# A change to a kernel

A Trainium2 kernel in Tile. Each change is traced through the code before it is run; then its result is given, and at the end why.

## The inputs

From the reference program:

~~~python
D_MODEL = 2048
BATCH = 1
SEQ = 256
DEPTH = 2
MIX_WIDTH = D_MODEL
DN_HEADS = 8
DN_HEAD_DIM = (MIX_WIDTH // 2) // DN_HEADS
DN_WIDTH = DN_HEADS * DN_HEAD_DIM
CONV_K = 4
CHUNK = 64
AT_HEAD_DIM = 64
AT_Q_HEADS = (MIX_WIDTH - DN_WIDTH) // AT_HEAD_DIM
AT_KV_HEADS = 2
AT_WIDTH = AT_Q_HEADS * AT_HEAD_DIM
AT_KV_WIDTH = AT_KV_HEADS * AT_HEAD_DIM
WINDOW = 128
ROPE_THETA = 10000.0
COL_SIZES = (3 * DN_WIDTH, DN_WIDTH, DN_HEADS, DN_HEADS, AT_WIDTH, AT_KV_WIDTH, AT_KV_WIDTH)
IN_COLS = 3 * DN_WIDTH + DN_WIDTH + 2 * DN_HEADS + AT_WIDTH + 2 * AT_KV_WIDTH
FFN_DIM = ((8 * D_MODEL + 3 * 256 - 1) // (3 * 256)) * 256
N_MOD = 6
EPS = 1e-6
kernel_name = "hybrid_deltanet_swa_sink_adaln_block"
_drawn_inputs = setup_inputs
def setup_inputs(seed: int = 0) -> dict:
    key = jax.random.key(seed)
    ks = jax.random.split(key, 20)
    f32 = jnp.float32
    nrm = lambda k, shp, s: jax.random.normal(k, shp, f32) * s
    return {
        "x": nrm(ks[0], (BATCH, SEQ, D_MODEL), 1.0),
        "c": nrm(ks[1], (BATCH, D_MODEL), 1.0),
        "ln_mix": 1.0 + nrm(ks[2], (DEPTH, D_MODEL), 0.02),
        "ln_ffn": 1.0 + nrm(ks[3], (DEPTH, D_MODEL), 0.02),
        "w_ada": nrm(ks[4], (DEPTH, D_MODEL, N_MOD * D_MODEL), D_MODEL ** -0.5),
        "b_ada": nrm(ks[5], (DEPTH, N_MOD * D_MODEL), 0.02),
        "w_in": nrm(ks[6], (DEPTH, D_MODEL, IN_COLS), D_MODEL ** -0.5),
        "dn_conv_w": nrm(ks[7], (DEPTH, CONV_K, 3 * DN_WIDTH), CONV_K ** -0.5),
        "dn_a_log": jnp.log(jax.random.uniform(ks[8], (DEPTH, DN_HEADS), f32, 1.0, 16.0)),
        "dn_dt_bias": jnp.log(jnp.expm1(jax.random.uniform(ks[9], (DEPTH, DN_HEADS), f32, 0.001, 0.1))),
        "dn_norm_w": 1.0 + nrm(ks[10], (DEPTH, DN_HEAD_DIM), 0.02),
        "attn_sinks": nrm(ks[11], (DEPTH, AT_Q_HEADS), 0.5),
        "w_out": nrm(ks[12], (DEPTH, MIX_WIDTH, D_MODEL), MIX_WIDTH ** -0.5),
        "w_gate_up": nrm(ks[13], (DEPTH, D_MODEL, 2 * FFN_DIM), D_MODEL ** -0.5),
        "w_down": nrm(ks[14], (DEPTH, FFN_DIM, D_MODEL), FFN_DIM ** -0.5),
        "ln_final": 1.0 + nrm(ks[15], (D_MODEL,), 0.02),
    }
def setup_inputs(seed=0):
    import zlib
    import numpy as np
    out = dict(_drawn_inputs(seed))
    spreads = {}
    factors = {'ln_mix': 3.748,
     'ln_ffn': 3.098,
     'dn_norm_w': 6.136,
     'attn_sinks': 42.515,
     'ln_final': 7.824}
    for name, (base, spread) in spreads.items():
        noise = np.random.default_rng([zlib.crc32(name.encode()), seed]).standard_normal(out[name].shape)
        drawn = base * np.exp(spread * noise) if base else spread * noise
        out[name] = __import__('jax').numpy.asarray(drawn.astype(out[name].dtype))
    for name, factor in factors.items():
        out[name] = (out[name] * factor).astype(out[name].dtype)
    return out
~~~

## The kernel

This version passes the check below. Parts that the changes do not touch are left out, as marked.

~~~python
import numpy as np
import concourse.bass as bass
import concourse.tile as tile
from concourse import mybir
F32 = mybir.dt.float32
F32R = mybir.dt.float32r
AF = mybir.ActivationFunctionType
ALU = mybir.AluOpType
PSUM = bass.MemoryType.PSUM
D, T, L, H, NH, FT = 2048, 256, 2, 8, 16, 44
# ... lines 11 to 17 stand in the diff
    def add(self, name, n):
        self.at[name] = (self.n, n)
        self.n += n
CONST = Cols()
# ... lines 22 to 26 left out
PAR = Cols()
# ... lines 28 to 31 left out
def constants():
# ... lines 33 to 43 left out
    out["id16"] = p % 16 == np.arange(16)[None, :]
    out["nid16"] = -1.0 * out["id16"]
# ... lines 46 to 51 stand in the diff
        self.nc, self.floor, self.end, self.count = nc, 0, 0, 0
# ... lines 53 to 59 stand in the diff
            n *= d
        if e == "tensor":
            m = out.shape[0]
# ... lines 63 to 67 left out
        self.clock[e] = t
        self.end = max(self.end, t)
# ... lines 70 to 77 left out
            return f(*a, **k)
        return call
# ... lines 80 to 100 stand in the diff
        return self.nc.clock["tensor"]
    def run(self, phase):
        nc = self.nc
        for item in sorted(self.live, key=lambda it: it[2]):
            if item[1] != phase or item[2] > self.now():
                continue
            nc.floor = nc.end = item[2]
            n = nc.count
            try:
                item[1] = next(item[0])
            except StopIteration:
                self.live.remove(item)
# ... lines 113 to 182 stand in the diff
        tc.tile_pool(name="ps", bufs=1, space=PSUM) as ps,
        tc.manual_schedule(),
    ):
        b = Build(nc, sb, ps)
        S = Steps(nc)
        pr = b.t("par", [128, PAR.n])
        cn = b.t("con", [128, CONST.n])
# ... lines 190 to 201 stand in the diff
        def C(name):
            a, n = CONST.at[name]
            return cn[:, a : a + n]
        ident, triX, ls = C("ident"), C("triX"), C("ls")
        tri, ones = triX[:, 0:128], triX[:, 128:256]
        one = ones[:, 0:1]
        half_c = b.t("halfc", [128, 2, 2])
        nc.vector.memset(half_c[:, 0, :], 0.5)
# ... lines 210 to 268 stand in the diff
                        out=w, in0=w, in1=ci, scale=1.0, scalar=0.0, op0=ALU.mult, op1=ALU.add, accum_out=pi
                    )
                else:
# ... lines 272 to 354 stand in the diff
            yield V_
            nc.vector.tensor_tensor(out=a[:, 1, :], in0=src, in1=a[:, 0, :].bitcast(F32), op=ALU.subtract)
            outs[at] = a
        def power(out, in_, which):
            nc.gpsimd.tensor_tensor(out=out, in0=in_, in1=half_c[:, which, :], op=ALU.pow)
        sums = {}
        def square_in(key, k):
            sq = b.t("th", [128, T], bufs=2)
            nc.scalar.activation(out=sq, in_=x[:, k, :], func=AF.Square)
            yield V_
            if k == 0:
                sums[key] = b.t("sacc", [128, T], bufs=1)
                nc.vector.tensor_copy(out=sums[key], in_=sq)
            else:
                nc.vector.tensor_tensor(out=sums[key], in0=sums[key], in1=sq, op=ALU.add)
        def rms(key):
            s = sums[key]
# ... lines 372 to 379 stand in the diff
            nc.vector.tensor_tensor(
                out=dg, in0=ident.unsqueeze(1).to_broadcast([128, 2, 128]),
                in1=r.unsqueeze(2).to_broadcast([128, 2, 128]), op=ALU.mult,
# ... lines 383 to 397 stand in the diff
                ys = []
                def scaled(k):
                    y = b.t("cv", [128, T], bufs=4)
# ... lines 401 to 405 left out
                for k in range(KT):
# ... lines 407 to 409 left out
                    s1 = M(l, sh, k, k + 1)
# ... lines 411 to 417 left out
        def add_x(q, gt, k, key=None):
# ... lines 419 to 421 left out
            if key:
                yield V_
                yield from square_in(key, k)
# ... lines 425 to 431 stand in the diff
                q = b.small()
                for k in range(KT):
                    at = slice(tb * 128, (tb + 1) * 128)
# ... lines 435 to 439 left out
                lo = b.t("balo", [128, 16], bufs=1)
# ... lines 441 to 446 left out
            na = b.t("nega", [128, 8], bufs=1)
# ... lines 448 to 470 left out
            for tb in range(2):
# ... lines 472 to 477 stand in the diff
                nc.scalar.copy(out=xs[i * 32 : i * 32 + 32, :], in_=q[(i ^ 1) * 32 : (i ^ 1) * 32 + 32, :])
# ... lines 479 to 481 left out
            nc.vector.tensor_tensor(out=y, in0=q, in1=C("cos"), op=ALU.mult)
# ... lines 483 to 490 stand in the diff
            yield from rope(qk, res)
            k = res[0]
            yield P_
            v = b.t("av", [128, 2, 128], bufs=1)
# ... lines 495 to 500 stand in the diff
                kk = b.t("ak", [128, T], bufs=2)
                for hh in range(2):
                    nc.scalar.copy(out=kk[hh * 64 : hh * 64 + 64, :], in_=k[n * 64 : n * 64 + 64, :])
                kks.append(kk)
            nc.vector.tensor_copy(out=v.rearrange("p a c -> p (a c)"), in_=q[:, 0:256])
            ns = b.t("nsink", [128, 16], bufs=2)
            nc.vector.tensor_scalar(out=ns, in0=P(f"sink{l}"), scalar1=-1.0, scalar2=None, op0=ALU.mult)
            got += kks + [v, ns]
        SPANS = ((0, 0, 128), (1, 128, 384))
        def attention(l, j, q, kv, outs):
# ... lines 511 to 520 left out
            for lo, hi, k0, k1 in ((0, 128, 0, 128), (128, 384, 0, 256)):
                for hh in range(2):
                    at = slice(hh * 64, hh * 64 + 64)
# ... lines 524 to 587 left out
            got = [None]
            yield from split_act(qo[:, 0:T], got, 0)
            outs[j] = got[0]
        def twice_silu(out, y):
            th = b.t("th", [128, T], bufs=2)
            nc.scalar.activation(out=th, in_=y, func=AF.Tanh, scale=0.5)
            yield V_
# ... lines 595 to 600 stand in the diff
            for d in (1, 2, 3):
                nc.vector.scalar_tensor_tensor(
                    out=y[:, d:], in0=q[:, : T - d], scalar=cw[:, 3 - d : 4 - d], in1=y[:, d:], op0=ALU.mult, op1=ALU.add
                )
                if d == 2:
# ... lines 606 to 611 stand in the diff
            yield from twice_silu(z, q)
            st["z"] = z
        def pairs(ap, s):
# ... lines 615 to 617 left out
        def delta(l, h, st, outs):
            while len(st["bg"]) < 2:
# ... lines 620 to 627 stand in the diff
            nc.tensor.matmul(qe[:, 128:256], ones, gt[:, 256:384], start=False, stop=True)
            nc.tensor.matmul(qe[:, 256:384], ls, gt[:, 256:384], start=True, stop=True)
# ... lines 630 to 642 left out
            kq = st["kq"]
# ... lines 644 to 692 left out
            nc.tensor.matmul(q, C("same"), R.rearrange("p c k -> p (c k)"), start=True, stop=True)
            qk = q.rearrange("p (a c k) -> p a c k", a=2, c=16)
# ... lines 695 to 720 left out
            vT, qv = st["v"], b.small()
# ... lines 722 to 736 left out
            nc.vector.tensor_tensor(
                out=pairs(y16, 16)[:, :, 0, :], in0=q[:, 0:128].rearrange("p (m b) -> p m b", b=16),
                in1=C("m16").unsqueeze(2).to_broadcast([128, 8, 16]), op=ALU.mult,
            )
            V = b.t("V", [128, 2, 128], bufs=2)
            for tb in range(2):
# ... lines 743 to 748 stand in the diff
            q = b.small()
            for blk in range(2):
                bs = slice(blk * 128, blk * 128 + 128)
                nc.tensor.matmul(
                    q[:, 128 + blk * 64 : 192 + blk * 64], U[:, bs], pairs(y16[:, bs], 16)[:, :, 0, :], start=True, stop=True
                )
                nc.tensor.matmul(
                    q[:, blk * 64 : blk * 64 + 64], y16[:, bs], pairs(U[:, bs], 16)[:, :, 1, :], start=True, stop=True
# ... lines 757 to 762 stand in the diff
                    out=w, in0=w, in1=q[:, c0 : c0 + 128].rearrange("p (m b) -> p m b", b=16), op=ALU.add
# ... lines 764 to 768 left out
            tiles = [(blk, j, slice(64 * j, 64 * j + 32), slice(64 * j + 32, 64 * j + 64)) for blk in range(2) for j in range(2)]
# ... lines 770 to 794 left out
            ra, rb = slice(0, 64), slice(64, 128)
# ... lines 796 to 824 left out
            q2 = b.small()
# ... lines 826 to 865 left out
        def swiglu(qg, qu, mids, f):
# ... lines 867 to 872 left out
            yield from split_act(md, mids, f)
        nw = []
        for l in range(L):
# ... lines 876 to 917 stand in the diff
                S.add(add_x(gemm(at_out), M(l, 2), k))
            for k in range(KT):
                S.add(add_x(gemm(dn_out), M(l, 2), k, f"f{l}"))
            ada.through(l, 3)
            hs, make = normed(f"f{l}", P(f"ln_ffn{l}"), l, 3, 4)
            for nb in range(NB):
                mids = [None] * NF
                if nb == 0:
                    qs = gemm_quad(make)
                    for f in range(2):
                        S.add(swiglu(*qs[2 * f : 2 * f + 2], mids, f))
                for f in range(0 if nb else 2, NF):
                    S.add(swiglu(gemm(hs), gemm(hs), mids, f))
                if nb == 0:
                    ada.through(l, 5)
# ... lines 933 to 943 stand in the diff
    a = {k: np.asarray(v) for k, v in inputs.items()}
    cc = np.ascontiguousarray
    def col(v):
        return v.reshape(-1, 128).T
    def row(v):
        return np.broadcast_to(v[None, :], (128, v.size))
    pars = {"ln_final": col(a["ln_final"])}
    for l in range(L):
# ... lines 952 to 954 left out
        pars[f"norm_w{l}"] = a["dn_norm_w"][l][:, None]
# ... lines 956 to 969 stand in the diff
        "w_ba": cc(w_in[..., 4096:4112].transpose(0, 2, 1, 3)),
        "w_ada": cc(a["w_ada"].reshape(L, D, 6, KT, 128).transpose(0, 2, 3, 4, 1)),
        "w_out": cc(
# ... lines 973 to 980 left out
    args = [nc.dram_tensor(n, v.shape, mybir.dt.from_np(v.dtype), kind="ExternalInput").ap() for n, v in ins.items()]
    args.append(nc.dram_tensor("out", (128, KT, T), F32, kind="ExternalOutput").ap())
# ... lines 983 to 987 left out
~~~

## The check

Each version is built for the chip and then run in the instruction-level simulator with its race detector on. The run must end, and the outputs must be finite and agree with the reference within bounds. A version can fail by a data race, a semaphore race, a deadlock, NaN or inf, wrong values, a read of memory that it has not written, or a refusal by the build. The simulator fills memory that was never written with NaN and refuses most reads of bytes that still belong to an earlier tile. Tile gives a tile its slot at its first write; tiles of one tag take their slots in the order in which the code first writes them, while other ready work may be reordered; a deadlock over slots is found when the kernel is built.

## Change 1, to the kernel above

~~~diff
--- before.py
+++ after.py
@@ -11,7 +11,13 @@
 KT = D // 128
 NF, NB = 11, 4
 EPS = 1e-6
+NACT = 31
 NEG = -1e30
+KINDS = ("aq", "k", "q", "v", "z")
+JOBS = [("ak", 0), ("av", 0)] + [(kind, h) for h in range(H) for kind in KINDS]
+EARLY = [(kind, h) for kind, h in JOBS if kind in ("ak", "av", "aq", "k", "q") or (kind == "v" and h < 2)]
+TILES = EARLY + [job for job in JOBS if job not in EARLY]
+GROUPS = ((0, 2), (2, 4), (4, 8), (8, 12), (12, 16))
 class Cols:
     def __init__(self):
         self.n, self.at = 0, {}
@@ -46,6 +52,7 @@
     n = np.arange(8)[None, :] % 4
     out["m16"] = -1.0 * ((p // 32 == n) & (p // 16 % 2 == 1))
     return np.concatenate([np.asarray(out[k], np.float32) for k in CONST.at], 1)
+P_, V_ = "P", "V"
 class Timed:
     PRICE = {"vector": (65, 1.05), "scalar": (120, 0.83), "gpsimd": (100, 2.2)}
     def __init__(self, nc):
@@ -53,7 +60,14 @@
         self.clock = {e: 0 for e in ("tensor", "vector", "scalar", "gpsimd")}
         for e in self.clock:
             setattr(self, e, Engine(self, e))
-        self.sync = nc.sync
+        self.loads = 0
+    def dma(self, out, in_, after=0):
+        n = 4
+        for d in out.shape:
+            n *= d
+        self.loads = max(self.loads, self.clock["tensor"], after) + n / 350
+        self.nc.sync.dma_start(out=out, in_=in_)
+        return self.loads + 2000
     def price(self, e, op, out, lhs):
         n = 1
         for d in out.shape[1:]:
@@ -80,21 +94,27 @@
 class Build:
     def __init__(self, nc, sb, ps):
         self.nc, self.sb, self.ps = nc, sb, ps
+        self.free = {"cv": 4}
         self.k = 0
     def t(self, tag, shape, dt=F32, bufs=None):
         self.k += 1
         return self.sb.tile(shape, dt, tag=tag, name=f"{tag}_{self.k}", bufs=bufs)
+    def take(self, tag):
+        while not self.free[tag]:
+            yield V_
+        self.free[tag] -= 1
+    def give(self, tag):
+        self.free[tag] += 1
     def big(self):
         self.k += 1
         return self.ps.tile([128, 512], F32, tag="pm", name=f"pm_{self.k}", bufs=3)
     def small(self):
         self.k += 1
         return self.ps.tile([128, 512], F32, tag="psm", name=f"psm_{self.k}", bufs=5)
-P_, V_ = "P", "V"
 class Steps:
     HOP = 200
     def __init__(self, nc):
-        self.nc, self.live = nc, []
+        self.nc, self.live, self.pump = nc, [], lambda: None
     def add(self, gen):
         self.live.append([gen, V_, self.nc.clock["tensor"] + self.HOP])
     def now(self):
@@ -113,70 +133,87 @@
             if nc.count > n:
                 item[2] = nc.end + self.HOP
         nc.floor = 0
-    def tick(self, between=None):
+    def tick(self):
         self.run(P_)
-        if between:
-            between()
+        self.pump()
         self.run(V_)
     def wait(self):
         n = self.nc.count
         self.tick()
         if self.nc.count == n:
-            later = [it[2] for it in self.live if it[2] > self.now()]
-            self.nc.clock["tensor"] = min(later) if later else self.now() + 100
+            self.nc.clock["tensor"] = min([it[2] for it in self.live if it[2] > self.now()] + [self.now() + 200])
     def drain(self):
         while self.live:
             self.wait()
 class Weights:
-    AHEAD, SPLIT = 6, 2
+    AHEAD, SPLIT, BUFS = 6, 4, 4
     def __init__(self, b):
-        self.b, self.units, self.got = b, [], {}
-        self.loaded = self.used = 0
+        self.b, self.nc = b, b.nc
+        self.units, self.parts, self.marks = [], [], {}
+        self.loaded = self.nsplit = self.p = 0
+        self.tiles, self.freed, self.ready, self.cur = {}, {}, {}, []
     def add(self, src, n):
+        u = len(self.units)
         self.units.append((src, n))
+        self.parts += [(u, lo, min(n, lo + 4)) for lo in range(0, n, 4)]
+    def mark(self, name):
+        self.marks[name] = len(self.units)
     def tile(self, src):
         for u in range(2):
             self.add(src[:, u * 1024 : u * 1024 + 1024], 8)
-    def quad(self, srcs):
-        srcs = list(srcs)
-        for u in range(2):
-            for src in srcs:
-                self.add(src[:, u * 1024 : u * 1024 + 1024], 8)
+    def across(self, src, lo, hi):
+        self.add(src[:, :, lo * 128 : hi * 128].rearrange("i p c -> p i c"), src.shape[0] * (hi - lo))
+    def quad(self, pairs):
+        for lo in range(0, KT, 4):
+            for src in pairs:
+                self.across(src, lo, lo + 4)
+    def unit(self):
+        return self.parts[min(self.p, len(self.parts) - 1)][0]
     def load(self, upto):
-        b = self.b
-        while self.loaded < min(upto, len(self.units)):
-            src, n = self.units[self.loaded]
-            w = b.t("w", [128, 1024], bufs=4)
-            b.nc.sync.dma_start(out=w[:, : n * 128], in_=src)
-            self.got[self.loaded] = [w, []]
+        while self.loaded < min(upto, len(self.units), self.loaded - len(self.tiles) + self.BUFS):
+            u = self.loaded
+            src, n = self.units[u]
+            w = self.b.t("w", [128, 1024], bufs=self.BUFS)
+            to = w[:, : n * 128]
+            if len(src.shape) == 3:
+                to = to.rearrange("p (i c) -> p i c", i=src.shape[1])
+            self.tiles[u] = (w, self.nc.dma(to, src, self.freed.get(u - self.BUFS, 0)))
             self.loaded += 1
-    def split(self, u, part):
-        if u >= len(self.units):
-            return
-        self.load(u + 1)
-        b, n = self.b, self.units[u][1]
-        w, parts = self.got[u]
-        if len(parts) > part:
-            return
-        lo, hi = 4 * part, min(n, 4 * part + 4)
-        if hi <= lo:
-            return
-        wh = b.t("wh", [128, 4, 128], F32R, bufs=8)
-        wl = b.t("wl", [128, 4, 128], F32R, bufs=8)
-        wv = w[:, lo * 128 : hi * 128].rearrange("p (k c) -> p k c", c=128)
-        b.nc.end = 0
-        b.nc.scalar.copy(out=wh[:, : hi - lo, :], in_=wv)
-        b.nc.floor = b.nc.end
-        b.nc.vector.tensor_tensor(
-            out=wl[:, : hi - lo, :], in0=wv, in1=wh[:, : hi - lo, :].bitcast(F32), op=ALU.subtract
-        )
-        b.nc.floor = 0
-        parts.append((wh, wl, b.nc.end))
-    def pair(self, u, k):
-        wh, wl, ready = self.got[u][1][k // 4]
-        self.b.nc.floor = ready
-        return wh[:, k % 4, :], wl[:, k % 4, :]
-def trunk(tc, xT, bada, crow, par, con, w_in, w_ba, w_ada, w_out, w_gu, w_dn, out):
+    def split(self, upto, force=True):
+        nc, b = self.nc, self.b
+        while self.nsplit < min(upto, len(self.parts)):
+            u, lo, hi = self.parts[self.nsplit]
+            if not force and (u >= self.loaded or self.tiles[u][1] > nc.clock["tensor"]):
+                return
+            self.load(u + 1)
+            w, arrival = self.tiles[u]
+            wh = b.t("wh", [128, 4, 128], F32R, bufs=8)
+            wl = b.t("wl", [128, 4, 128], F32R, bufs=8)
+            wv = w[:, lo * 128 : hi * 128].rearrange("p (k c) -> p k c", c=128)
+            nc.floor, nc.end = arrival, 0
+            nc.scalar.copy(out=wh[:, : hi - lo, :], in_=wv)
+            nc.floor = nc.end
+            nc.vector.tensor_tensor(
+                out=wl[:, : hi - lo, :], in0=wv, in1=wh[:, : hi - lo, :].bitcast(F32), op=ALU.subtract
+            )
+            nc.floor = 0
+            self.ready[self.nsplit] = [(wh[:, i, :], wl[:, i, :], nc.end) for i in range(hi - lo)]
+            self.nsplit += 1
+            if hi == self.units[u][1]:
+                self.tiles.pop(u)
+                self.freed[u] = nc.end
+    def here(self):
+        u = self.unit()
+        return self.cur or self.p in self.ready or (u < self.loaded and self.tiles[u][1] <= self.nc.clock["tensor"])
+    def part(self):
+        self.split(self.p + 1)
+        self.p += 1
+        return self.ready.pop(self.p - 1)
+    def block(self):
+        if not self.cur:
+            self.cur = self.part()
+        return self.cur.pop(0)
+def trunk(tc, xT, bada, c, par, con, w_in, w_ba, w_ada, w_out, w_gu, w_dn, out):
     nc = Timed(tc.nc)
     with (
         tc.tile_pool(name="sb", bufs=1) as sb,
@@ -190,12 +227,14 @@
         x = b.t("x", [128, KT, T])
         cs = b.t("cs", [128, D])
         mod = b.t("mod", [128, L, 96])
-        nc.sync.dma_start(out=cs, in_=crow)
-        nc.sync.dma_start(out=mod, in_=bada)
-        nc.sync.dma_start(out=pr, in_=par)
-        nc.sync.dma_start(out=x[:, 0:8, :], in_=xT[:, 0:8, :])
-        nc.sync.dma_start(out=x[:, 8:16, :], in_=xT[:, 8:16, :])
-        nc.sync.dma_start(out=cn, in_=con)
+        def wide(a):
+            return CONST.at[a][0]
+        nc.gpsimd.memset(cs[0:32, :], 0.0)
+        nc.dma(mod, bada)
+        nc.dma(pr, par)
+        nc.dma(cs[0:1, :], c)
+        nc.dma(cn[:, : wide("ls")], con[:, : wide("ls")])
+        x_at = [nc.dma(x[:, lo : lo + 4, :], xT[:, lo : lo + 4, :]) for lo in range(0, KT, 4)]
         def P(name, lo=0, hi=None):
             a, n = PAR.at[name]
             return pr[:, a + lo : a + (n if hi is None else hi)]
@@ -210,59 +249,72 @@
         nc.vector.memset(half_c[:, 1, :], -0.5)
         W = Weights(b)
         for l in range(L):
-            W.quad(w_in[l, i] for i in range(4))
-            for i in range(4, 42):
-                W.tile(w_in[l, i])
+            if l == 0:
+                for lo, hi in GROUPS[:-1]:
+                    n = 8 // (hi - lo)
+                    for i in range(0, len(EARLY), n):
+                        W.across(w_in[0, i : i + n], lo, hi)
+            W.mark(f"mix{l}")
+            if l > 0:
+                W.quad([w_in[l, 0:2], w_in[l, 2:4]])
+            for job in JOBS[4:] if l else JOBS:
+                src = w_in[l, TILES.index(job)]
+                if l == 0 and job in EARLY:
+                    W.add(src[:, GROUPS[-1][0] * 128 :], KT - GROUPS[-1][0])
+                else:
+                    W.tile(src)
+            W.mark(f"out{l}")
             for half in range(2):
                 for c in range(KT):
                     W.add(w_out[l, half, c // 2][:, (c % 2) * 1024 : (c % 2) * 1024 + 1024], 8)
-            W.quad(w_gu[l, f, g] for f in range(2) for g in range(2))
+            W.mark(f"ffn{l}")
+            W.quad([w_gu[l, f] for f in range(2)])
             for nb in range(NB):
                 for f in range(2 if nb == 0 else 0, NF):
                     for g in range(2):
                         W.tile(w_gu[l, nb * NF + f, g])
+                if nb == 0:
+                    W.mark(f"down{l}")
                 for k in range(KT):
                     W.add(w_dn[l, nb, k][:, 0:768], 6)
                     W.add(w_dn[l, nb, k][:, 768:1408], 5)
-        per_layer = len(W.units) // L
-        for i in range(4):
-            cv = cs[:, i * 512 : i * 512 + 512]
-            th = b.t("kq", [128, 512], bufs=2)
-            nc.scalar.activation(out=th, in_=cv, func=AF.Tanh, scale=0.5)
-            nc.vector.tensor_scalar(out=th, in0=th, scalar1=0.5, scalar2=0.5, op0=ALU.mult, op1=ALU.add)
-            nc.vector.tensor_tensor(out=cv, in0=th, in1=cv, op=ALU.mult)
+        W.mark("end")
         class Ada:
+            BUFS = 3
             def __init__(self):
-                self.todo = [
-                    (l, m, k, i) for l in range(L) for m in (1, 0, 2, 4, 3, 5) for k in range(KT) for i in range(2)
+                self.todo = [(0, m, k, i) for k in range(KT) for m in (1, 0) for i in range(2)]
+                self.todo += [
+                    (l, m, k, i) for l in range(L) for m in (1, 0, 2, 4, 3, 5)[2 if l == 0 else 0 :] for k in range(KT)
+                    for i in range(2)
                 ]
                 self.pos = {it: n for n, it in enumerate(self.todo)}
-                self.nload = self.ndone = 0
-                self.tiles = {}
-                e = lambda l, u: l * per_layer + u - 8
-                self.due = [
-                    (64, 0), (160, e(0, 116)), (192, e(0, 160)), (304, e(1, 0)), (352, e(1, 116)), (384, e(1, 160))
+                self.nload = self.nstart = self.ndone = self.force = 0
+                self.tiles, self.sums, self.freed, self.have = {}, {}, {}, set()
+                self.due = [(64, W.marks["mix0"])] + [
+                    (n, W.marks[at] - 8)
+                    for n, at in ((140, "out0"), (160, "ffn0"), (192, "down0"), (304, "mix1"), (352, "ffn1"), (384, "down1"))
                 ]
+                self.quiet = [W.marks[at] for at in ("ffn0", "mix1", "ffn1", "end")]
             def want(self, u):
                 lo_n, lo_u = self.due[0]
                 for n, uu in self.due[1:]:
                     if u < uu:
-                        return lo_n + int((n - lo_n) * (u - lo_u) / (uu - lo_u) + 0.999)
+                        return lo_n + int((n - lo_n) * max(0, u - lo_u) / (uu - lo_u) + 0.999)
                     lo_n, lo_u = n, uu
                 return lo_n
-            def load(self, tag="wada", unit=0):
+            def load(self):
                 l, m, k, i = self.todo[self.nload]
-                w = b.t(tag, [128, 1024], bufs=4 if tag == "w" else 3)
-                nc.sync.dma_start(out=w, in_=w_ada[l, m, k][:, i * 1024 : i * 1024 + 1024])
-                self.tiles[self.nload] = (w, unit)
+                w = b.t("wada", [128, 1024], bufs=self.BUFS)
+                src = w_ada[l, m, k][:, i * 1024 : i * 1024 + 1024]
+                self.tiles[self.nload] = (w, nc.dma(w, src, self.freed.get(self.nload - self.BUFS, 0)))
                 self.nload += 1
-            def compute(self, eng):
-                l, m, k, i = self.todo[self.ndone]
-                w, _ = self.tiles.pop(self.ndone)
-                self.ndone += 1
-                if i == 0:
-                    self.part = b.t("n2", [128, 2], bufs=4)
-                part = self.part
+            def compute(self, n, eng):
+                l, m, k, i = self.todo[n]
+                w, _ = self.tiles.pop(n)
+                if (l, m, k) not in self.sums:
+                    self.sums[l, m, k] = [b.t("n2", [128, 2], bufs=6), 0]
+                got = self.sums[l, m, k]
+                part = got[0]
                 ci, pi = cs[:, i * 1024 : i * 1024 + 1024], part[:, i : i + 1]
                 if eng == "dve":
                     nc.vector.tensor_tensor_reduce(
@@ -272,83 +324,95 @@
                     nc.gpsimd.tensor_tensor(out=w, in0=w, in1=ci, op=ALU.mult)
                     yield V_
                     nc.scalar.activation(out=w, in_=w, func=AF.Copy, accum_out=pi)
-                    yield V_
-                if i == 1:
+                self.freed[n] = nc.end
+                self.ndone += 1
+                yield V_
+                got[1] += 1
+                if got[1] == 2:
                     at = m * 16 + k
                     nc.vector.scalar_tensor_tensor(
                         out=mod[:, l, at : at + 1], in0=part[:, 0:1], scalar=part[:, 1:2],
                         in1=mod[:, l, at : at + 1], op0=ALU.add, op1=ALU.add,
                     )
+                    self.have.add((l, m, k))
+                    del self.sums[l, m, k]
             def through(self, l, m):
-                last = self.pos[l, m, KT - 1, 1]
-                while self.ndone <= last:
-                    if self.nload == self.ndone:
+                self.force = self.pos[l, m, KT - 1, 1] + 1
+                while not all((l, m, k) in self.have for k in range(KT)):
+                    if self.nload == self.nstart < self.force:
                         self.load()
-                    for _ in self.compute("dve"):
-                        pass
-            def unit(self, u, t):
-                if t == 0:
-                    n = min(self.want(u + 3), len(self.todo))
-                    while self.nload < n and self.nload - self.ndone < 3:
-                        self.load(unit=u)
-                elif t % 2 and self.nload > self.ndone and self.tiles[self.ndone][1] <= u - 2:
+                    S.wait()
+            def step(self, u):
+                n = min(self.want(u + 3), len(self.todo))
+                while self.nload < n and self.nload - self.ndone < self.BUFS:
+                    self.load()
+                hush = any(at - 3 <= u <= at for at in self.quiet)
+                while self.nstart < self.nload and self.tiles[self.nstart][1] <= S.now():
+                    if hush and self.nstart >= self.force:
+                        return
                     late = {e: nc.clock[e] - S.now() for e in ("vector", "gpsimd")}
                     if late["gpsimd"] < 1000:
-                        S.add(self.compute("pool"))
+                        S.add(self.compute(self.nstart, "pool"))
                     elif late["vector"] < 300:
-                        S.add(self.compute("dve"))
+                        S.add(self.compute(self.nstart, "dve"))
+                    else:
+                        return
+                    self.nstart += 1
+                    S.run(V_)
         ada = Ada()
+        first, na, nw = [], 0, 0
+        for n, upto in zip([0] + [len(EARLY) * (hi - lo) // 8 for lo, hi in GROUPS[:-1]], [hi for _, hi in GROUPS]):
+            m = upto * 4 - na
+            both = [((i + 1) / m, 0, na + i + 1) for i in range(m)] + [((i + 0.5) / n, 1, nw + i + 1) for i in range(n)]
+            first += [e[1:] for e in sorted(both)]
+            na, nw = na + m, nw + n
+        first.insert(40, (2, 0))
+        def pump():
+            while first:
+                kind, n = first[0]
+                if kind == 0 and ada.nload - ada.ndone < ada.BUFS:
+                    ada.load()
+                elif kind == 1 and len(W.tiles) < W.BUFS:
+                    W.load(n)
+                elif kind == 2:
+                    nc.dma(cn[:, wide("ls") :], con[:, wide("ls") :])
+                else:
+                    break
+                first.pop(0)
+            u = W.unit()
+            if not first:
+                W.load(u + W.AHEAD + 1)
+            W.split(W.p + W.SPLIT, force=False)
+            ada.step(u)
         def M(l, m, lo=0, hi=16):
             return mod[:, l, m * 16 + lo : m * 16 + hi]
-        def mm3(q, wp, a, first, last):
-            wh, wl = wp
+        def mm3(q, w, a, first, last):
+            wh, wl, nc.floor = w
             nc.tensor.matmul(q, wh, a[:, 0, :], start=first, stop=False)
             nc.tensor.matmul(q, wh, a[:, 1, :], start=False, stop=False)
             nc.tensor.matmul(q, wl, a[:, 0, :], start=False, stop=last)
             nc.floor = 0
-        def gemm(acts):
-            q = b.big()[:, 0:T]
-            n, done = len(acts), 0
-            while done < n:
-                u = W.used
-                m = W.units[u][1]
-                W.split(u, 0)
-                W.split(u, 1)
-                for k in range(m):
-                    if k % 2 == 0:
-                        ada.unit(u, k // 2)
-                    if k == 4:
-                        W.load(u + W.AHEAD + 1)
-                    S.tick((lambda: W.split(u + W.SPLIT, k // 4)) if k % 4 == 0 else None)
-                    while acts[done + k] is None:
-                        S.wait()
-                    mm3(q, W.pair(u, k), acts[done + k], done + k == 0, done + k == n - 1)
-                W.got.pop(u)
-                W.used += 1
-                done += m
+        def gemm(acts, lo=0, hi=None, bank=b.big):
+            hi = len(acts) if hi is None else hi
+            q = bank()[:, 0:T]
+            for k in range(lo, hi):
+                S.tick()
+                while acts[k] is None or not W.here():
+                    S.wait()
+                mm3(q, W.block(), acts[k], k == lo, k == hi - 1)
             return q
         def gemm_quad(make):
-            qs = [b.big() if i < 2 else b.small() for i in range(4)]
-            u = W.used
+            qs = [(b.big() if i < 2 else b.small())[:, 0:T] for i in range(4)]
             for k, a in enumerate(make()):
+                if k % 4 == 0:
+                    ws = [W.part() for _ in range(4)]
                 for i in range(4):
-                    v = u + 4 * (k // 8) + i
-                    W.split(v, k % 8 // 4)
-                    mm3(qs[i][:, 0:T], W.pair(v, k % 8), a, k == 0, k == KT - 1)
-                    if k % 4 == 3 and k < KT - 1:
-                        W.split(v + 4 * (k // 4 % 2), (k // 4 + 1) % 2)
-                if k == 4:
-                    W.load(u + 8)
-                if k % 8 == 7:
-                    for i in range(4):
-                        W.got.pop(u + 4 * (k // 8) + i)
-                if k > 8 and k % 2:
-                    W.load(u + 8 + (k - 7) // 2)
-            W.used += 8
-            W.load(W.used + W.AHEAD)
-            return [q[:, 0:T] for q in qs]
+                    mm3(qs[i], ws[i][k % 4], a, k == 0, k == KT - 1)
+                W.load(W.unit() + W.AHEAD + 1)
+                W.split(W.p + 1 + k % 4)
+            return qs
         def act_tile():
-            return b.t("act", [128, 2, T], F32R, bufs=31)
+            return b.t("act", [128, 2, T], F32R, bufs=NACT)
         def split_act(src, outs, at):
             a = act_tile()
             nc.scalar.copy(out=a[:, 0, :], in_=src)
@@ -372,8 +436,12 @@
             q = b.small()
             for tb in range(2):
                 nc.tensor.matmul(q[:, tb : tb + 1], s[:, tb * 128 : (tb + 1) * 128], one, start=True, stop=True)
-            m = b.t("n2", [128, 2], bufs=4)
-            nc.vector.tensor_scalar(out=m, in0=q[:, 0:2], scalar1=1.0 / D, scalar2=EPS, op0=ALU.mult, op1=ALU.add)
+            return rms_row([q[:, 0:2]])
+        def rms_row(qs):
+            m = b.t("n2", [128, 2], bufs=6)
+            for i, q in enumerate(qs):
+                to = m if len(qs) == 1 else m[:, i : i + 1]
+                nc.vector.tensor_scalar(out=to, in0=q, scalar1=1.0 / D, scalar2=EPS, op0=ALU.mult, op1=ALU.add)
             r = b.t("n2r", [128, 2], bufs=2)
             power(r, m, 1)
             dg = b.t("do", [128, 2, 128], bufs=2)
@@ -383,15 +451,12 @@
             )
             q2 = b.small()
             nc.tensor.matmul(q2[:, 0:T], ones, dg.rearrange("p a c -> p (a c)"), start=True, stop=True)
-            rb = b.t("ry", [128, T], bufs=2)
-            nc.scalar.copy(out=rb, in_=q2[:, 0:T])
-            return rb
+            return q2[:, 0:T]
         def normed(key, ln, l, sh, sc):
             S.drain()
             g = b.t("gain", [128, 16], bufs=2)
             nc.vector.scalar_tensor_tensor(out=g, in0=M(l, sc), scalar=1.0, in1=ln, op0=ALU.add, op1=ALU.mult)
-            for v in (2, 3):
-                W.split(W.used + v, 0)
+            W.split(W.p + 4)
             rb = rms(key)
             hs = []
             def make():
@@ -425,7 +490,50 @@
             if key == f"m{L}":
                 yield V_
                 nc.scalar.activation(out=x[:, k, :], in_=x[:, k, :], func=AF.Copy, scale=P("ln_final", k, k + 1))
+        def first_normed(rb, ln, hs):
+            g = b.t("gain", [128, 16], bufs=2)
+            for k in range(KT):
+                while (0, 1, k) not in ada.have or (0, 0, k) not in ada.have:
+                    yield V_
+                gk, s1 = g[:, k : k + 1], M(0, 0, k, k + 1)
+                nc.vector.scalar_tensor_tensor(
+                    out=gk, in0=M(0, 1, k, k + 1), scalar=1.0, in1=ln[:, k : k + 1], op0=ALU.add, op1=ALU.mult
+                )
+                y = b.t("cv", [128, T], bufs=4)
+                nc.vector.scalar_tensor_tensor(out=y, in0=x[:, k, :], scalar=gk, in1=rb, op0=ALU.mult, op1=ALU.mult)
+                yield V_
+                a = act_tile()
+                nc.scalar.activation(out=a[:, 0, :], in_=y, func=AF.Identity, bias=s1)
+                yield V_
+                nc.vector.scalar_tensor_tensor(
+                    out=a[:, 1, :], in0=y, scalar=s1, in1=a[:, 0, :].bitcast(F32), op0=ALU.add, op1=ALU.subtract
+                )
+                hs[k] = a
+        slots = {}
+        def partial(i):
+            if i // 2 not in slots:
+                slots[i // 2] = b.t("act", [128, 2, T], F32, bufs=NACT)
+            return slots[i // 2][:, i % 2, :]
+        def keep(q, i, begin, pending):
+            to = partial(i)
+            if not begin:
+                nc.vector.tensor_tensor(out=to, in0=q, in1=to, op=ALU.add)
+            elif nc.clock["scalar"] < nc.clock["vector"]:
+                nc.scalar.copy(out=to, in_=q)
+            else:
+                nc.vector.tensor_copy(out=to, in_=q)
+            pending.remove(i)
+            yield from ()
+        def added(q, i, then):
+            to = partial(i)
+            nc.vector.tensor_tensor(out=to, in0=q, in1=to, op=ALU.add)
+            if i % 2:
+                del slots[i // 2]
+            yield V_
+            yield from then(to)
         def betas(l, hs, ws, got):
+            while None in hs:
+                yield V_
             ba = b.t("ba", [128, 2, 16], bufs=1)
             for tb in range(2):
                 yield P_
@@ -472,6 +580,7 @@
                 nc.vector.tensor_tensor(out=g[:, tb, :], in0=g[:, tb, :], in1=na, op=ALU.mult)
             got += [beta, g]
         def rope(q, res):
+            yield from b.take("cv")
             xs = b.t("cv", [128, T], bufs=4)
             y = b.t("ry", [128, T], bufs=2)
             for i in range(4):
@@ -483,8 +592,13 @@
             nc.gpsimd.tensor_tensor(out=xs, in0=xs, in1=C("sin"), op=ALU.mult)
             yield V_
             nc.vector.tensor_tensor(out=y, in0=y, in1=xs, op=ALU.add)
+            b.give("cv")
             res.append(y)
-        def kv_heads(l, qk, qv, got):
+        def kv_heads(l, kvq, got):
+            while len(kvq) < 2:
+                yield V_
+            qk, qv = kvq
+            yield from b.take("cv")
             vT = b.t("cv", [128, T], bufs=4)
             nc.scalar.copy(out=vT, in_=qv)
             res = []
@@ -495,6 +609,7 @@
             q = b.small()
             for tb in range(2):
                 nc.tensor.transpose(q[:, tb * 128 : tb * 128 + 128], vT[:, tb * 128 : tb * 128 + 128], ident)
+            b.give("cv")
             yield V_
             kks = []
             for n in range(2):
@@ -595,6 +710,7 @@
             nc.vector.scalar_tensor_tensor(out=out, in0=th, scalar=1.0, in1=y, op0=ALU.add, op1=ALU.mult)
         def conv_silu(l, out, q, ct, st, name):
             cw = P(f"conv{l}", ct * 4, ct * 4 + 4)
+            yield from b.take("cv")
             y = b.t("cv", [128, T], bufs=4)
             nc.scalar.activation(out=y, in_=q, func=AF.Copy, scale=cw[:, 3:4])
             yield V_
@@ -606,6 +722,7 @@
                     yield V_
             yield V_
             yield from twice_silu(out, y)
+            b.give("cv")
             st[name] = out
         def gate(q, st):
             z = b.t("z", [128, T], bufs=2)
@@ -620,8 +737,8 @@
                 yield V_
             beta, g = st["bg"]
             gt = b.t("w3", [128, 384], bufs=5)
-            nc.gpsimd.tensor_scalar(out=gt[:, 0:256], in0=triX, scalar1=g[:, 0, h : h + 1], scalar2=None, op0=ALU.mult)
-            nc.gpsimd.tensor_scalar(out=gt[:, 256:384], in0=tri, scalar1=g[:, 1, h : h + 1], scalar2=None, op0=ALU.mult)
+            nc.gpsimd.tensor_tensor(out=gt[:, 0:256], in0=triX, in1=g[:, 0, h : h + 1].to_broadcast([128, 256]), op=ALU.mult)
+            nc.gpsimd.tensor_tensor(out=gt[:, 256:384], in0=tri, in1=g[:, 1, h : h + 1].to_broadcast([128, 128]), op=ALU.mult)
             yield P_
             qe = b.small()
             nc.tensor.matmul(qe[:, 0:256], ls, gt[:, 0:256], start=True, stop=False)
@@ -743,6 +860,7 @@
                 nc.scalar.activation(
                     out=V[:, tb, :], in_=qv[:, tb * 128 : tb * 128 + 128], func=AF.Copy, scale=rk[:, tb : tb + 1]
                 )
+            yield from b.take("cv")
             sq = b.t("cv", [128, T], bufs=4)
             nc.scalar.activation(out=sq, in_=kq[:, 1, :], func=AF.Square)
             yield P_
@@ -757,6 +875,7 @@
                 )
             for tb in range(2):
                 nc.tensor.matmul(q[:, 256 + tb : 257 + tb], sq[:, tb * 128 : tb * 128 + 128], one, start=True, stop=True)
+            b.give("cv")
             yield V_
             for w, c0 in ((pairs(Wi, 16)[:, :, 0, :], 128), (pairs(U, 16)[:, :, 1, :], 0)):
                 nc.vector.tensor_tensor(
@@ -876,42 +995,84 @@
             t_ = b.t(f"nw{l}", [128, 1])
             nc.vector.tensor_scalar(out=t_, in0=P(f"norm_w{l}"), scalar1=0.5, scalar2=None, op0=ALU.mult)
             nw.append(t_)
-        for n in range(6):
-            ada.load("wada" if n % 2 else "w")
-        for k in range(KT):
-            for _ in square_in("m0", k):
-                pass
-        for n in range(64):
-            for _ in ada.compute("dve"):
-                pass
-            if ada.nload < 64:
-                ada.load("wada" if ada.nload % 2 else "w")
-        W.load(4)
+        for i in range(4):
+            cv = b.small()
+            nc.tensor.matmul(cv, ones[0:32, :], cs[0:32, i * 512 : i * 512 + 512], start=True, stop=True)
+            th = b.t("kq", [128, 512], bufs=2)
+            nc.scalar.activation(out=th, in_=cv, func=AF.Tanh, scale=0.5)
+            nc.vector.tensor_scalar(out=th, in0=th, scalar1=0.5, scalar2=0.5, op0=ALU.mult, op1=ALU.add)
+            nc.vector.tensor_tensor(out=cs[:, i * 512 : i * 512 + 512], in0=th, in1=cv, op=ALU.mult)
+        wba = b.t("cv", [128, 16, 16], bufs=4)
+        nc.dma(wba, w_ba[0])
+        pump()
+        qs = [b.big()[:, 0:1] for _ in range(2)]
+        for i in range(8):
+            nc.floor = x_at[i // 2]
+            sq = b.t("kq", [128, 2, T], bufs=2)
+            nc.scalar.activation(out=sq, in_=x[:, 2 * i : 2 * i + 2, :], func=AF.Square)
+            for k in range(2):
+                for tb in range(2):
+                    nc.tensor.matmul(
+                        qs[tb], sq[:, k, tb * 128 : tb * 128 + 128], one,
+                        start=i == k == 0, stop=i == 7 and k == 1,
+                    )
+        nc.floor = 0
+        rb = b.t("ry", [128, T], bufs=2)
+        nc.scalar.copy(out=rb, in_=rms_row(qs))
+        ws = b.t("kq", [128, 16, 2, 16], F32R, bufs=2)
+        nc.scalar.copy(out=ws[:, :, 0, :], in_=wba)
+        nc.vector.tensor_tensor(out=ws[:, :, 1, :], in0=wba, in1=ws[:, :, 0, :].bitcast(F32), op=ALU.subtract)
+        S.pump = pump
+        hs = [None] * KT
+        S.add(first_normed(rb, P("ln_mix0"), hs))
+        pending = []
+        for g, (lo, hi) in enumerate(GROUPS[:-1]):
+            for i in range(len(EARLY)):
+                while len(pending) > 4:
+                    S.wait()
+                q = gemm(hs, lo, hi, b.big if i % 8 < 3 else b.small)
+                pending.append(i)
+                S.add(keep(q, i, g == 0, pending))
         for l in range(L):
-            ada.through(l, 0)
-            hs, make = normed(f"m{l}", P(f"ln_mix{l}"), l, 0, 1)
-            wba = b.t("cv", [128, 16, 16], bufs=4)
-            nc.sync.dma_start(out=wba, in_=w_ba[l])
-            qk, qv, qq, qk0 = gemm_quad(make)
-            kv, bgs = [], []
-            ws = b.t("kq", [128, 16, 2, 16], F32R, bufs=2)
-            nc.scalar.copy(out=ws[:, :, 0, :], in_=wba)
-            nc.vector.tensor_tensor(out=ws[:, :, 1, :], in0=wba, in1=ws[:, :, 0, :].bitcast(F32), op=ALU.subtract)
-            S.add(kv_heads(l, qk, qv, kv))
+            kvq, kv, bgs = [], [], []
+            quad = {}
+            if l > 0:
+                ada.through(l, 0)
+                wba = b.t("cv", [128, 16, 16], bufs=4)
+                nc.dma(wba, w_ba[l])
+                hs, make = normed(f"m{l}", P(f"ln_mix{l}"), l, 0, 1)
+                quad = dict(zip(JOBS, gemm_quad(make)))
+                ws = b.t("kq", [128, 16, 2, 16], F32R, bufs=2)
+                nc.scalar.copy(out=ws[:, :, 0, :], in_=wba)
+                nc.vector.tensor_tensor(out=ws[:, :, 1, :], in0=wba, in1=ws[:, :, 0, :].bitcast(F32), op=ALU.subtract)
+            def project(kind, h, then):
+                if (kind, h) in quad:
+                    S.add(then(quad[kind, h]))
+                elif l == 0 and (kind, h) in EARLY:
+                    i = TILES.index((kind, h))
+                    S.add(added(gemm(hs, *GROUPS[-1]), i, then))
+                else:
+                    S.add(then(gemm(hs)))
+            def put(q):
+                kvq.append(q)
+                yield from ()
+            project("ak", 0, put)
+            project("av", 0, put)
+            S.add(kv_heads(l, kvq, kv))
             S.add(betas(l, hs, ws, bgs))
             at_out, dn_out = [None] * 8, [None] * 8
             for h in range(H):
-                S.add(attention(l, h, gemm(hs) if h else qq, kv, at_out))
+                project("aq", h, lambda q, h=h: attention(l, h, q, kv, at_out))
                 while h > 1 and dn_out[h - 2] is None:
                     S.wait()
                 kq = b.t("kq", [128, 2, T], bufs=2)
                 st = {"kq": kq, "bg": bgs}
-                S.add(conv_silu(l, kq[:, 0, :], gemm(hs) if h else qk0, 8 + h, st, "k"))
+                project("k", h, lambda q, h=h, kq=kq, st=st: conv_silu(l, kq[:, 0, :], q, 8 + h, st, "k"))
                 S.add(delta(l, h, st, dn_out))
-                S.add(conv_silu(l, kq[:, 1, :], gemm(hs), h, st, "q"))
-                vT = b.t("cv", [128, T], bufs=4)
-                S.add(conv_silu(l, vT, gemm(hs), 16 + h, st, "v"))
-                S.add(gate(gemm(hs), st))
+                project("q", h, lambda q, h=h, kq=kq, st=st: conv_silu(l, kq[:, 1, :], q, h, st, "q"))
+                vT = b.t("vT", [128, T], bufs=2)
+                project("v", h, lambda q, h=h, vT=vT, st=st: conv_silu(l, vT, q, 16 + h, st, "v"))
+                project("z", h, lambda q, st=st: gate(q, st))
             st["end"] = True
             ada.through(l, 2)
             for k in range(KT):
@@ -933,11 +1094,13 @@
                 for k in range(KT):
                     S.add(add_x(gemm(mids), M(l, 5), k, f"m{l + 1}" if nb == NB - 1 else None))
         S.drain()
-        rb = rms(f"m{L}").unsqueeze(1).to_broadcast([128, 2, T])
+        rb = b.t("ry", [128, T], bufs=2)
+        nc.scalar.copy(out=rb, in_=rms(f"m{L}"))
+        rb = rb.unsqueeze(1).to_broadcast([128, 2, T])
         for i, k in enumerate(range(0, KT, 2)):
             eng = nc.gpsimd if i in (2, 5) else nc.vector
             eng.tensor_tensor(out=x[:, k : k + 2, :], in0=x[:, k : k + 2, :], in1=rb, op=ALU.mult)
-            nc.sync.dma_start(out=out[:, k : k + 2, :], in_=x[:, k : k + 2, :])
+            nc.dma(out[:, k : k + 2, :], x[:, k : k + 2, :])
 def kernel(**inputs):
     import concourse.bacc as bacc
     from concourse.bass_utils import run_bass_kernel_spmd
@@ -956,14 +1119,13 @@
         pars[f"sink{l}"] = row(a["attn_sinks"][l])
         pars[f"a_log{l}"] = row(a["dn_a_log"][l])
         pars[f"dt{l}"] = row(a["dn_dt_bias"][l])
-    order = [5136, 5264]
-    for h in range(H):
-        order += [4112 + 128 * h, 1024 + 128 * h, 128 * h, 2048 + 128 * h, 3072 + 128 * h]
+    first = {"ak": 5136, "av": 5264, "aq": 4112, "k": 1024, "q": 0, "v": 2048, "z": 3072}
+    order = [first[kind] + 128 * h for kind, h in TILES]
     w_in = a["w_in"].reshape(L, KT, 128, -1)
     ins = {
         "xT": cc(a["x"][0].T.reshape(KT, 128, T).transpose(1, 0, 2)),
         "bada": cc(a["b_ada"].reshape(L, 96, 128).transpose(2, 0, 1)),
-        "crow": cc(row(a["c"][0])),
+        "c": cc(a["c"]),
         "par": cc(np.concatenate([pars[k] for k in PAR.at], 1)),
         "con": constants(),
         "w_in": cc(np.stack([w_in[..., c : c + 128] for c in order], 1).transpose(0, 1, 3, 2, 4)).reshape(L, 42, 128, 2048),
~~~

### Trace

1. The hunks in order.
- Constants: `JOBS`, `EARLY`, `TILES`, `GROUPS`.
- `Timed.dma` replaces `self.sync`.
- `take`/`give` count tag "cv" (4 slots).
- `Steps.pump` replaces `between`.
- `Weights`: parts, arrival times, `across`, reordered `quad`.
- Preamble: `cs` comes from one row, `con` in two loads, x in four.
- `Ada`: new order, `have`, `force`, tag "n2" with 6 slots.
- `gemm` takes a K range and a bank, and `gemm_quad` takes parts.
- `rms` returns PSUM.
- `first_normed` makes hs, and `keep` and `added` hold partial sums in tag "act".
- `delta`: broadcast multiply on gpsimd. `vT` gets its own tag, 2 slots.
- Main loop goes through `project`; the host orders columns by `TILES`.

2. Does the weight order match its use? `JOBS` has 2 + 8·5 = 42 entries. `EARLY` has 2 + 24 + 2 = 28, in `JOBS` order: ak, av, aq0, k0, q0, v0, aq1, k1, q1, v1, aq2 and so on. Group (0,2) takes n = 4, so 7 units of 4 tiles × 2 blocks. (4,8) takes n = 2, so 14 units. Both divide 28. The view "i p c -> p i c" lays the blocks out tile by tile, and `for i in range(len(EARLY))` with `gemm(hs, lo, hi, ...)` eats them in that order. A middle trip, i = 13 in group (4,8), reads the second half of unit 6 of that group. The last range (12,16) is added in `JOBS` order, 4 blocks for an early job and 16 for z or a late v. `project` is called in ak, av, aq, k, q, v, z order, the same.

3. Layer 1: `W.quad([w_in[l, 0:2], w_in[l, 2:4]])` holds tiles 0..3, which are ak, av, aq0, k0, and `dict(zip(JOBS, ...))` gives them those names. The rest is `JOBS[4:]`, starting at q0. Each unit of `quad` is two tiles × four k, so its two parts are one tile each. `ws = [W.part() for _ in range(4)]` therefore takes four tiles for one k group. For the FFN, `w_gu[l, f]` carries g in its first axis, so the results are f0g0, f0g1, f1g0, f1g1, as `qs[2 * f : 2 * f + 2]` expects.

4. Slots of w: `self.loaded - len(self.tiles) + self.BUFS` lets a load happen only with fewer than 4 unsplit tiles. A tile is popped once its last part's reads are written. When a forced split needs u ≥ loaded, all earlier units are popped, so the load goes through. wh/wl: `gemm` has one part in `cur` plus at most 4 ahead. `gemm_quad` has 4 in `ws` and, at k = 3, `W.split(W.p + 4)` makes 4 more: 8 of 8. At k = 4 the old four have had their last matmul written before the ninth is requested.

5. Are all `cs` rows defined? `memset(cs[0:32, :], 0.0)`, then row 0 by DMA. The matmul with `ones[0:32, :]` sums rows 0..31, giving c on all 128 partitions. Out is 512 fp32, one bank. `in0=th, in1=cv` has one PSUM input, which the Trainium skill's PSUM page allows. The write goes to the columns just read, and later matmuls read other columns. `ones` must lie before "ls" in `CONST`; those lines are left out.

6. First RMS: two `big` tiles, each with one start (`i == k == 0`) and its own bank, so neither start clears the other's bits. Sixteen k are summed, and `rms_row` scales each column into `m`. The result is copied to "ry". Rope needs "ry" only after ak's last gemm, which needs hs[15], so the last read of `rb` is already written.

7. `rms` returning PSUM: at the end it is copied before gpsimd reads it. In `normed` the reader of `rb` is in left-out lines, and a gpsimd reader there would be illegal; the printed lines do not show it. Banks: `rb` plus two smalls in the quad, 3 of 5.

8. Ada. Order is k-major for the first 64, pairs adjacent. Is a half-written `part` ever read? `got[1] += 1` runs only after the instruction writing that column is written, and the sum is made at 2. `step` loads up to 64 by itself, since `want` gives int(64.999) = 64 for early u, and the entries of `first` then load further ones. The total stays below 384 and the compute follows `todo`, so only the pacing shifts. `through` raises `force`, loads when nothing is unstarted and ticks. `hush` lets items below `force` pass, so it ends.

9. Can `pump` stick? A head of kind 0 waits for `nload - ndone < 3`. `step` keeps starting arrived tiles, and `wait` moves the clock by up to 200 each time. A head of kind 1 waits on w tiles; with four loaded, `here` turns true as the clock passes the arrival. Both move on.

10. Tag "act": 28 partial halves take 14 tiles, hs 16, so 30 of 31. Pair i//2 is dropped at odd i, and the even half starts first because its item has the earlier time. Outputs: after head 4, 9 pairs are free, capacity 10, need about 9. After head 5, 11 free, capacity 12, need about 11. After head 6, 12 free, capacity 13, need 7 + 6 = 13. dn6 would be the fourteenth. aq7 is i = 25 and frees pair 12 four blocks later, while a delta takes many steps. Tight, yet it holds by the order of work. dn7 comes after z7, when hs is no longer read.

11. Partial banks: up to 5 results may be live. Within i%8 the split is 3 and 5, but from i = 27 to the next group's 0 a window of five holds four bigs. `keep` becomes due 200 after its gemm, and each block ticks, so about one is pending. No instruction of `keep` waits on the next gemm.

12. "cv": of the counted users only `kv_heads` holds one while it takes another; the others finish without a second, so four suffice for them. `wba` and `first_normed` take without counting. `wba` has been read before counted users start, and `first_normed` ends before ak's sum. Each `give` follows the last printed read. Step 11's kind of wait for a bank behind a blocked `take` would need four held over a whole 5 µs gemm.

13. "kq": `ws` holds one slot until `betas` is done. `while None in hs` is satisfied before ak's gemm ends, so kq of head 1 finds its slot. "vT": two heads live, guarded by `dn_out[h - 2] is None`.

14. Operands: `added` hands SBUF to rope, conv and kv. ScalarE copies between partitions as before, and vector inputs both start at partition 0. The gpsimd broadcast multiply reads only SBUF. Lambdas bind h, kq and st; l and kv are still this layer's, since `normed` drains first.

15. Weighing: the riskiest new access is the partial sums sharing "act" with hs and the outputs, closed by the head order, in which the pairs have their last reads before the outputs that need their slots. The remaining doubts are a slot deadlock found at the build and the unseen reader of `rb`. Nothing printed leads to a failure, so the forecast is a pass.

Verdict before the run: it passes the check (chance of passing: 72 in 100).

### Result

The version passed the check.

## Why change 1 passed

A near version deadlocked:

~~~text
DeadlockException: Deadlock detected!
Tile cv_647_2886 (needed by I-2887, InstActivation from kernel.py::91) is waiting for a slot of tag 'cv' of pool 'sb' (bufs=4); all of that tag's slots are held by cv_550_2454, cv_632_2805, cv_635_2820, cv_643_2860.
Tile wada_652_2908 (needed by I-2909, InstDMACopy from kernel.py::68) is waiting for a slot of tag 'wada' of pool 'sb' (bufs=3); all of that tag's slots are held by wada_611_2721, wada_627_2788, wada_639_2839.
If the tiles on a line above must be live at the same time, raise bufs= for their tag or give some of them another tag.
  line 1130, in kernel: with tile.TileContext(nc) as tc:
~~~

From that version to this one (the hunks that bear on the fault; 8 others are left out):

~~~diff
--- before.py
+++ after.py
@@ -94,8 +95,15 @@
     def __init__(self, nc, sb, ps):
         self.nc, self.sb, self.ps = nc, sb, ps
+        self.free = {"cv": 4}
         self.k = 0
     def t(self, tag, shape, dt=F32, bufs=None):
         self.k += 1
         return self.sb.tile(shape, dt, tag=tag, name=f"{tag}_{self.k}", bufs=bufs)
+    def take(self, tag):
+        while not self.free[tag]:
+            yield V_
+        self.free[tag] -= 1
+    def give(self, tag):
+        self.free[tag] += 1
     def big(self):
         self.k += 1
@@ -574,4 +581,5 @@
             got += [beta, g]
         def rope(q, res):
+            yield from b.take("cv")
             xs = b.t("cv", [128, T], bufs=4)
             y = b.t("ry", [128, T], bufs=2)
@@ -585,4 +593,5 @@
             yield V_
             nc.vector.tensor_tensor(out=y, in0=y, in1=xs, op=ALU.add)
+            b.give("cv")
             res.append(y)
         def kv_heads(l, kvq, got):
@@ -590,4 +599,5 @@
                 yield V_
             qk, qv = kvq
+            yield from b.take("cv")
             vT = b.t("cv", [128, T], bufs=4)
             nc.scalar.copy(out=vT, in_=qv)
@@ -600,4 +610,5 @@
             for tb in range(2):
                 nc.tensor.transpose(q[:, tb * 128 : tb * 128 + 128], vT[:, tb * 128 : tb * 128 + 128], ident)
+            b.give("cv")
             yield V_
             kks = []
@@ -700,4 +711,5 @@
         def conv_silu(l, out, q, ct, st, name):
             cw = P(f"conv{l}", ct * 4, ct * 4 + 4)
+            yield from b.take("cv")
             y = b.t("cv", [128, T], bufs=4)
             nc.scalar.activation(out=y, in_=q, func=AF.Copy, scale=cw[:, 3:4])
@@ -711,4 +723,5 @@
             yield V_
             yield from twice_silu(out, y)
+            b.give("cv")
             st[name] = out
         def gate(q, st):
@@ -848,4 +861,5 @@
                     out=V[:, tb, :], in_=qv[:, tb * 128 : tb * 128 + 128], func=AF.Copy, scale=rk[:, tb : tb + 1]
                 )
+            yield from b.take("cv")
             sq = b.t("cv", [128, T], bufs=4)
             nc.scalar.activation(out=sq, in_=kq[:, 1, :], func=AF.Square)
@@ -862,4 +876,5 @@
             for tb in range(2):
                 nc.tensor.matmul(q[:, 256 + tb : 257 + tb], sq[:, tb * 128 : tb * 128 + 128], one, start=True, stop=True)
+            b.give("cv")
             yield V_
             for w, c0 in ((pairs(Wi, 16)[:, :, 0, :], 128), (pairs(U, 16)[:, :, 1, :], 0)):
@@ -1056,5 +1071,5 @@
                 S.add(delta(l, h, st, dn_out))
                 project("q", h, lambda q, h=h, kq=kq, st=st: conv_silu(l, kq[:, 1, :], q, h, st, "q"))
-                vT = b.t("cv", [128, T], bufs=4)
+                vT = b.t("vT", [128, T], bufs=2)
                 project("v", h, lambda q, h=h, vT=vT, st=st: conv_silu(l, vT, q, 16 + h, st, "v"))
                 project("z", h, lambda q, st=st: gate(q, st))
~~~

The easiest place to break was tag "cv", with 4 slots. A fifth tile may be written only after an earlier tile's last access. If that access is emitted behind the waiting instruction on an engine whose order is fixed, as `tc.manual_schedule()` fixes it here, and no other slot of the tag can come free, the build finds a cycle. That rule comes from the message and from Tile's slot rule.

The near version put the long-lived value tile in "cv" through `vT = b.t("cv", [128, T], bufs=4)`, and its short users took slots uncounted. Its message shows `cv_647_2886` at an InstActivation waiting behind four holders. Likely the activation writes a convolution's `y` or delta's `sq`, and one or more holders are value tiles; the message does not name these. The `wada` wait is likely a consequence, its releases being stuck behind the same block.

This version uses `vT = b.t("vT", [128, T], bufs=2)`, bounded by `while h > 1 and dn_out[h - 2] is None`. It also makes `rope`, `kv_heads`, `conv_silu` and delta's `sq` run `yield from b.take("cv")` before the first write; `wba`, `first_normed` and `scaled` still take slots uncounted. `while not self.free[tag]` then postpones emission instead of placing a blocked instruction in the queue, and `b.give("cv")` comes only after the last use is emitted. Only `kv_heads` holds one "cv" tile while `rope` takes another, so the counted users cannot exhaust four slots in a circle.

The trace in hindsight. The forecast was right. Steps 12 and 13 decided it: counted "cv" slots, and `vT` in its own tag guarded by the output from two heads back. The slot recount agrees: 28 halves make 14 "act" tiles, plus 16 makes 30 of 31; after head 6 there are 12 free pairs, so capacity 13.

Step 12's "whole 5 µs gemm" is an estimate, since the tensor pricing lines are left out. Step 7's reader of `rb` and step 5's place of `ones` also rested on left-out lines. Steps 10 and 11 rested partly on pacing ("Tight", "about one is pending"). The result settles these for this built schedule in the simulator: no slot deadlock and no refused operand. A chip run is not run.

To carry over. When generators share a small tile tag and are emitted in a modelled order, check that no holder's last access can be stuck behind the write that waits for its slot; a counted slot, taken before the first write and given back after the last access is emitted, is one way, as for the counted users of "cv" here, and so is giving tiles that live across a whole head, like `vT`, their own guarded tag.
